# A change to a kernel

A Trainium2 kernel in raw Bass. Each change is traced through the code before it is run; then its result is given, and at the end why.

## The inputs

From the reference program:

~~~python
D_MODEL = 1024
BATCH = 1
SEQ = 1024
DEPTH = 1
D_CONV = 512
CONV_K = 3
N_HEADS = 8
HEAD_DIM = 64
D_ATTN = N_HEADS * HEAD_DIM
N_IDX_HEADS = 8
IDX_DIM = 64
TOPK_MAX = 256
Q_BLOCK = 128
N_BUCKETS = 32
MAX_EXACT = 16
MAX_DISTANCE = 128
D_FF = -(-8 * D_MODEL // (3 * 256)) * 256
EPS = 1e-6
PROJ_SIZES = (
    D_CONV, D_CONV, D_CONV,
    D_ATTN, HEAD_DIM, HEAD_DIM,
    N_IDX_HEADS * IDX_DIM, IDX_DIM,
    N_IDX_HEADS,
    D_MODEL, D_MODEL,
)
N_PROJ = int(sum(PROJ_SIZES))
PROJ_SPLITS = [int(v) for v in np.cumsum(PROJ_SIZES)[:-1]]
DEPTH_2 = 2
N_A = DEPTH_2 // 2
N_B = DEPTH_2 - N_A
EXPAND = 2
A_WIDTH = EXPAND * D_MODEL
POOL_WINDOWS = (2, 4, 8, 16)
N_POOL_GROUPS = len(POOL_WINDOWS)
GROUP_WIDTH = A_WIDTH // N_POOL_GROUPS
N_HEADS_2 = D_MODEL // HEAD_DIM
N_KV_HEADS = max(1, N_HEADS_2 // 8)
GQA_GROUPS = N_HEADS_2 // N_KV_HEADS
B_WIDTH = N_HEADS_2 * HEAD_DIM
WINDOW = 128
BLOCK = 128
NEG_INF = -1e30
_drawn_inputs = setup_inputs
def setup_inputs(seed=0):
    out = dict(first_inputs(seed))
    for name, value in second_inputs(seed + 1).items():
        if name != "x":
            out[name + "_2"] = value
    return out
def setup_inputs(seed=0):
    import zlib
    import numpy as np
    out = dict(_drawn_inputs(seed))
    spreads = {}
    factors = {'b_gate': 8.0,
     'g_ffn': 4.18,
     'g_final': 2.687,
     'norm_g_2': 4.14,
     'ada_b_2': 3.817,
     'a_scale_2': 3.036,
     'kv_norm_g_2': 8.0,
     'kv_ada_b_2': 8.0,
     'b_sinks_2': 37.023,
     'rel_bias_2': 3.197}
    for name, (base, spread) in spreads.items():
        noise = np.random.default_rng([zlib.crc32(name.encode()), seed]).standard_normal(out[name].shape)
        drawn = base * np.exp(spread * noise) if base else spread * noise
        out[name] = __import__('jax').numpy.asarray(drawn.astype(out[name].dtype))
    for name, factor in factors.items():
        out[name] = (out[name] * factor).astype(out[name].dtype)
    return out
~~~

## The kernel

This version passes the check below. Parts that the changes do not touch are left out, as marked.

~~~python
from contextlib import ExitStack
import numpy as np
import concourse.bass as bass
from concourse import mybir
F32 = mybir.dt.float32
FR = mybir.dt.float32r
ALU = mybir.AluOpType
ACT = mybir.ActivationFunctionType
AXX = mybir.AxisListType.X
S = 1024
NT = 8
T = 4096
# ... lines 13 to 25 left out
class Signal:
    def __init__(self, table, name, sem, step):
        self.table, self.name, self.sem, self.step, self.n = table, name, sem, step, 0
    def up(self, *events):
        self.n += self.step
        for event in events:
            self.table[event] = (self.name, self.n)
        return self.sem
class Ins:
    def then_inc(self, sem, n):
        return self
class Engine:
    def __init__(self, e):
        self.e, self.passed = e, {}
    def wait_ge(self, signal, n):
        if signal is not None and self.passed.get(signal.name, 0) < n:
            self.e.wait_ge(signal.sem, n)
            self.passed[signal.name] = n
    def matmul(self, *a, **k):
        return self.e.matmul(*a, **k) if self.e else Ins()
    def transpose(self, *a, **k):
        return self.e.transpose(*a, **k) if self.e else Ins()
    def activation(self, *a, **k):
        return self.e.activation(*a, **k) if self.e else Ins()
    def tensor_tensor(self, *a, **k):
        return self.e.tensor_tensor(*a, **k) if self.e else Ins()
    def scalar_tensor_tensor(self, *a, **k):
        return self.e.scalar_tensor_tensor(*a, **k) if self.e else Ins()
    def tensor_scalar(self, *a, **k):
        return self.e.tensor_scalar(*a, **k) if self.e else Ins()
    def tensor_copy(self, *a, **k):
        return self.e.tensor_copy(*a, **k) if self.e else Ins()
    def reciprocal(self, *a, **k):
        return self.e.reciprocal(*a, **k) if self.e else Ins()
# ... lines 60 to 69 left out
    def tensor_reduce(self, *a, **k):
        return self.e.tensor_reduce(*a, **k) if self.e else Ins()
    def dma_start(self, *a, **k):
        return self.e.dma_start(*a, **k) if self.e else Ins()
# ... lines 74 to 78 left out
class Half:
    def __init__(self, ap):
        self.ap, self.before, self.taken = ap, [], 0
class Blocks:
# ... lines 83 to 90 stand in the diff
        self.passes = 0
class Net:
    def __init__(self, nc, A, C, out, mem, known, dry):
        self.nc, self.A, self.C, self.out, self.mem, self.dry = nc, A, C, out, mem, dry
        (self.table, self.places, self.plan, self.unit_no, self.blocks, self.first, self.last, self.raw_of, self.raw_free,
         self.slot_of, self.slot_free, self.dropped, self.maker, self.reserved) = known
        self.by = "pool"
        self.sig = {}
        self.units = self.n_blocks = 0
    def tell(self, name, sem, step=1):
        self.sig[name] = Signal(self.table, name, sem, step)
        return self.sig[name]
    def at(self, *event):
        if self.dry:
            return None, 0
        name, n = self.table[event]
        return self.sig[name], n
    def sb(self, name, tile, cols=S, dt=F32, off=0, parts=128):
# ... lines 109 to 114 left out
    def dram(self, name, shape):
        if name not in self.mem:
            self.mem[name] = self.nc.dram_tensor(name, shape, F32)
        return self.mem[name].ap()
    def setup(self):
# ... lines 120 to 126 left out
        if "ps" not in self.mem:
            self.mem["ps"] = [self.nc.alloc_psum_tensor(f"ps{i}", [128, S], F32) for i in range(4)]
        self.halves = [Half(t[:, h * 512:h * 512 + 512]) for t in self.mem["ps"] for h in (0, 1)]
        self.pool4, self.takes = [0, 1, 2, 3], 0
# ... lines 131 to 135 left out
        self.ident = small("ident", 128)
        self.ones = small("ones", 128)
        self.flip = small("flip", 128)
        self.vec = small("vec", V_ALL)
# ... lines 140 to 180 left out
        self.X = [m(f"X{j}", 8 + j) for j in range(NT)]
        self.XO = [m(f"XO{j}", j) for j in range(NT)]
        self.B2 = self.seven("B2", {"B11": 8, "B21": 12, "T1": 16, "T2": 20, "T3": 24, "B22": 28, "T4": 32})
        self.B3 = self.seven("B3", {"B11": 16, "B21": 20, "T1": 24, "T3": 28, "T2": 32, "B22": 0, "T4": 4})
        self.mh = [m(f"mh{j}", 16 + j, FR) for j in range(8)]
# ... lines 186 to 191 stand in the diff
        self.GP = ([place(i, 2) for i in (4, 5)] + [place(16 + 8 * (g % 2) + i, 4) for g in range(4) for i in range(4)]
                   + self.G)
# ... lines 194 to 198 left out
        self.GA = [(m(f"gah{z}", z, FR), m(f"gal{y}", y, FR)) for z, y in gat]
        self.gz, self.gy = [m(f"gz{z}", z) for z, y in gat], [m(f"gy{y}", y) for z, y in gat]
# ... lines 201 to 219 stand in the diff
        self.gd = self.dram("gdist", [24, 384])
        self.cv = self.dram("cv", [512, S])
        self.gates = self.dram("gates", [2048, S])
# ... lines 223 to 227 left out
        half = lambda x: [x[:, 0:512], x[:, 512:1024]]
        five = lambda name, X: Norm(name, X, t[0], t[1], half(t[2]), half(t[3])[:1], half(t[3])[1:] + half(t[4]))
        self.n1 = Norm("n1", self.XT, None, t[1], None, half(t[3])[:1],
                       half(t[3])[1:] + half(t[4]) + half(t[0]) + half(t[2]))
        self.spare = [m(f"spare{i}", t) for i, t in enumerate((34, 35, 14, 15))]
# ... lines 233 to 239 stand in the diff
            return self.sb(f"{name}{n}{i}", MAIN + i, 512, dt, off)[:, :]
        return Blocks(name, *({block: [parts(t + i, off, dt, n) for i in range(4)] for block, t in tiles.items()}
                              for off, dt, n in ((0, FR, "h"), (2048, FR, "l"), (2048, F32, "s"))))
    def v(self, base):
        return lambda j: self.vec[:, base + j:base + j + 1]
    def g3(self, i):
        return lambda j: self.gs[:, 8 * i + j:8 * i + j + 1]
    def md(self, c):
        return lambda j: self.mod[:, c + j:c + j + 1]
    def g12s(self, j):
        return self.g12[:, j:j + 1]
    def take(self, e, key, wide=True, ring=None):
        self.takes += 1
        if ring is not None:
            place = [ring.pop(0)]
            ring.extend(place)
        elif wide:
            i = min(self.pool4, key=lambda i: max(h.taken for h in self.halves[2 * i:2 * i + 2]))
            place = self.halves[2 * i:2 * i + 2]
        else:
            place = [min((self.halves[2 * i + h] for i in self.pool4 for h in (0, 1)), key=lambda x: x.taken)]
        for half in place:
            for before in half.before:
                e.wait_ge(*self.at("free", before))
            half.before, half.taken = [key], self.takes
        self.places[key] = place[0].ap if len(place) == 1 else self.mem["ps"][i][:, :]
        return self.places[key]
    def ps(self, key):
        return self.places[key]
# ... lines 269 to 286 left out
    def w8(self, w, c0, n=128, k0=0, nk=8):
        src = w[k0:k0 + nk * 128, c0:c0 + n].rearrange("(k p) n -> p k n", p=128)
        return src, nk, n
    def add_raw(self, name, tile, after=()):
        self.raws.append([(name, self.sb(f"raw{name}", tile)), tuple(after)])
    def add_slot(self, tile, after=()):
# ... lines 293 to 330 left out
    def unit(self, key, w8):
        u = self.new_unit(key, w8)
        n = w8[1] * w8[2] // 2
        for c in (0, n):
            self.new_block("w", u, c, n, frees=(u,) if c else ())
        return u
    def pair(self, key, w0, w1):
        u = self.new_unit(key, w0)
        v = self.new_unit(key, w1)
        b0 = self.n_blocks
        kinds = ("A11", "s1", "s2", "s3", "A12", "s4", "A22")
        at = {kind: b0 + i for i, kind in enumerate(kinds)}
# ... lines 343 to 349 left out
    def pairs_begun(self, keys, w0s, w1s):
        us = [(self.new_unit(key, w0), self.new_unit(key, w1)) for key, w0, w1 in zip(keys, w0s, w1s)]
# ... lines 352 to 366 left out
    def sp_w(self, e, key, ahead=4):
        while self.n_sp < min((self.unit_no[key] if key is not None else 0) + ahead, len(self.plan)):
            u = self.n_sp
            src, nk, n = self.plan[u]
            for event in self.raw_free[u]:
                e.wait_ge(*self.at(*self.free_of(event)))
            name, raw = self.raw_of[u]
            e.dma_start(raw[:, 0:nk * n].rearrange("p (k n) -> p k n", k=nk), src).then_inc(
                self.sig[f"raw{name}"].up(("raw", u)), 16)
            self.n_sp += 1
    def act_w(self, e, key, ahead=6):
        while self.n_act < self.upto(key, ahead):
            b = self.n_act
            kind, u, c, n, pair = self.blocks[b]
            for event in self.slot_free[b]:
                e.wait_ge(*self.at(*event))
            e.wait_ge(*(self.at("raw", u) if kind == "w" else self.at("wsum", b)))
            src = self.raw_of[u][1][:, c:c + n] if kind == "w" else self.block_sum(b)
            e.activation(self.block_hi(b)[:, 0:n], src, ACT.Copy).then_inc(self.sig["whi"].up(("bhi", b)), 1)
            self.n_act += 1
    def block_sums(self, e, b, signal):
        kind, u, c, n, pair = self.blocks[b]
        u, v, at = pair
        r0, r1 = self.raw_of[u][1], self.raw_of[v][1]
        low, high = slice(0, 512), slice(512, 1024)
        for event in self.slot_free[b]:
# ... lines 393 to 412 left out
    def low_w(self, e, who, key, ahead, signal):
        end, at = self.upto(key, ahead), self.made_by[who]
# ... lines 415 to 436 left out
    def gemm(self, e, key, u, acts, halves=(0, 1), col0=0, m=128, hooks={}, end=True, wide=True):
# ... lines 438 to 465 left out
        half = self.halves[2 * i + h]
        for before in half.before:
            e.wait_ge(*self.at("free", before))
        self.takes += 1
        half.before, half.taken = [key], self.takes
        self.places[key] = self.mem["ps"][i][:, :]
        return self.places[key]
    def gemm2(self, e, keys, us, acts, h, m=(128, 128), hooks={}):
        outs = [self.take_half(e, key, i, h) for i, key in enumerate(keys)]
        c = slice(h * 512, h * 512 + 512)
        for k in range(NT):
            hi, lo, ready = acts[k]
# ... lines 478 to 499 left out
    def by_norm(self, nm, hi, lo, p=(0, 0)):
        return [(hi[k], lo[k], [[("nhi", nm.name, p[h], h, k), ("nlo", nm.name, p[h], h, k)] for h in (0, 1)])
                for k in range(NT)]
# ... lines 503 to 525 left out
    def pe_pair(self, e, key, w0, w1, B, hooks={}):
        u, at = self.pair(key, w0, w1)
# ... lines 528 to 536 left out
    def pe_begin(self, e, keys, ws, B, hooks={}):
        us = [self.new_unit((key, "begin"), w) for key, w in zip(keys, ws)]
        bs = [[self.new_block("w", u, 512 * half, frees=(u,) if half else ()) for u in us] for half in (0, 1)]
        for half, name in enumerate(("P1", "P2")):
# ... lines 541 to 546 left out
        for event in free:
# ... lines 548 to 550 left out
        vec, U, V = self.sig["vec"], o[:, 0:512], o[:, 512:1024]
# ... lines 552 to 562 left out
    def dve_c12(self, e, key, o, to, free=()):
        e.wait_ge(*self.at("U", key))
        e.wait_ge(*self.at("prod", key, "P3"))
        for event in free:
# ... lines 567 to 574 left out
    def act_square(self, e, nm, j, h, event):
# ... lines 576 to 596 left out
    def add_square(self, e, nm, a, h, j, signal):
        c = slice(h * 512, h * 512 + 512)
        acc = (nm.acc, nm.acc2)[a]
# ... lines 600 to 614 left out
    def pe_sums(self, e, nm, h):
        p = self.take(e, ("sums", nm.name, h), nm.two)
        for i in range(4):
            c = slice(h * 512 + i * 128, h * 512 + i * 128 + 128)
            e.wait_ge(*self.at("acc", nm.name, 0, h, 7))
            ins = e.matmul(p[:, i:i + 1], nm.acc[:, c], self.ones[:, 0:1], start=True, stop=True)
            if nm.two:
                e.wait_ge(*self.at("acc", nm.name, 1, h, 7))
                ins = e.matmul(p[:, 512 + i:513 + i], nm.acc2[:, c], self.ones[:, 0:1], start=True, stop=True)
        ins.then_inc(self.sig["prod"].up(("prod", "sums", nm.name, h)), 1)
    def r8s(self, nm, h):
        return self.r8[:, h * 16:h * 16 + (8 if nm.two else 4)]
    def dve_sums(self, e, nm, h, diagonal=True):
        p, r = self.ps(("sums", nm.name, h)), self.r8s(nm, h)
        vec = self.sig["vec"]
# ... lines 630 to 634 left out
            e.tensor_scalar(r[:, 4:8], r[:, 0:4], 1e-6, None, ALU.mult).then_inc(vec.up(("mean", nm.name, h, 1)), 1)
# ... lines 636 to 653 left out
    def act_sums(self, e, nm, h):
        r = self.r8s(nm, h)
        e.wait_ge(*self.at("mean", nm.name, h))
        e.activation(r, r, ACT.Sqrt).then_inc(self.sig["evac"].up(("root", nm.name, h)), 1)
    def pe_rstd(self, e, nm, h):
        p = self.ps(("sums", nm.name, h))
        for k in range(2 if nm.two else 1):
            i = h * (2 if nm.two else 1) + k
            e.wait_ge(*self.at("diag", nm.name, h, k))
            e.matmul(p[:, k * 512:k * 512 + 512], self.ones[:, :], nm.dg[i % len(nm.dg)], start=True, stop=True).then_inc(
                self.sig["prod"].up(("prod", "rstd", nm.name, h, k)), 1)
    def act_rstd(self, e, nm, h):
        c = slice(h * 512, h * 512 + 512)
        p = self.ps(("sums", nm.name, h))
        for k in range(2 if nm.two else 1):
            e.wait_ge(*self.at("prod", "rstd", nm.name, h, k))
            marks = [("r", nm.name, h, k)] + ([("free", ("sums", nm.name, h))] if k or not nm.two else [])
# ... lines 671 to 680 stand in the diff
            if j < NT:
                i = self.sc_place(nm, p, j)
                s = nm.sc[i % len(nm.sc)]
                e.wait_ge(*self.at("r", nm.name, h, 1 if nm.two else 0))
                if i >= len(nm.sc):
                    e.wait_ge(*self.at("scfree", nm.name, i - len(nm.sc)))
# ... lines 687 to 692 left out
                    self.sig["vec"].up(*marks), 1)
            k = j - 1
# ... lines 695 to 701 stand in the diff
                marks = ("nlo", nm.name, p, h, k), ("scfree", nm.name, i)
                if shift is None:
                    e.tensor_tensor(lo[k][:, c], s, hi[k][:, c].bitcast(F32), ALU.subtract).then_inc(
                        self.sig["vlo"].up(*marks), 1)
# ... lines 706 to 714 stand in the diff
            e.wait_ge(*self.at("scaled", nm.name, p, h, j))
            done = self.sig["ahi"].up
            if shift is not None and j % 2:
# ... lines 718 to 734 stand in the diff
                self.sig["plo"].up(("nlo", nm.name, p, h, j), ("scfree", nm.name, i)), 1)
            if j in hooks:
                hooks[j]()
    def act_square2(self, e, nm, j, h, event, first=()):
        c, i = slice(h * 512, h * 512 + 512), 8 * h + j
        e.wait_ge(*self.at(*event))
        for before in first if i < 4 else [("prod", "sq", nm.name, (i - 4) // 8, (i - 4) % 8)]:
            e.wait_ge(*self.at(*before))
        e.activation(nm.sq[i % 4], nm.X[j][:, c], ACT.Square).then_inc(self.sig["evac"].up(("sq", nm.name, h, j)), 1)
    def ps2(self, nm, h):
        return self.halves[2 * self.reserved["norm", nm.name][0] + h].ap
    def pe_square2(self, e, nm, h, j):
# ... lines 747 to 751 left out
        sq = nm.sq[(8 * h + j) % 4]
# ... lines 753 to 757 left out
        vec, r = self.sig["vec"], self.r8s(nm, h)
# ... lines 759 to 764 left out
        e.tensor_scalar(r[:, 4:8], r[:, 4:8], 1.0 / S, None, ALU.mult).then_inc(vec.up(("mean", nm.name, h, 1)), 1)
# ... lines 766 to 787 left out
        for event in events:
# ... lines 789 to 793 left out
    def dve_scale(self, e, nm, j, h, g, before=()):
        c = slice(h * 512, h * 512 + 512)
        r = self.ps2(nm, h) if nm.two else self.ps(("sums", nm.name, h))[:, 0:512]
        e.wait_ge(*self.at("prod", "rstd", nm.name, h, 1 if nm.two else 0))
        for event in before:
# ... lines 799 to 806 left out
    def block_low(self, e, B, block, i, src, shift=None):
        e.wait_ge(*self.at("sethi", B.name, block, i))
        done = self.sig["vlo"].up(("setlo", B.name, block, i))
        hi = B.hi[block][i].bitcast(F32)
# ... lines 811 to 815 left out
    def act_high(self, e, B, block, i, src, shift=None):
# ... lines 817 to 823 left out
    def dve_set0(self, e, nm, B, g, shift=lambda j: None, js=range(NT + 1)):
# ... lines 825 to 829 left out
    def act_set0(self, e, nm, B, shift=lambda j: None, js=range(NT)):
# ... lines 831 to 833 left out
    def dve_set1(self, e, nm, B, g, after, hooks={}, shift=None):
        vec = self.sig["vec"]
# ... lines 836 to 838 left out
        for event in after:
# ... lines 840 to 879 left out
    def act_set1(self, e, nm, B, after, hooks={}, shift=None):
        x1 = [nm.X[j][:, 512:1024] for j in range(NT)]
        for event in after:
# ... lines 883 to 893 left out
    def dve_times_norm(self, e, nm, h, g, js=range(NT)):
# ... lines 895 to 899 left out
    def sp_start(self, e):
        A, C, sig = self.A, self.C, self.sig
# ... lines 902 to 982 left out
        turned = lambda *tile: lambda: self.act_turned(e, *tile)
        def square():
            self.act_square1(e, 5)
            self.act_turned(e, 0, 6)
# ... lines 987 to 992 left out
        self.act_scaled(e, self.n1, 0, 0, self.ah, hooks={
            0: turned(0, 3), 1: turned(0, 4), 2: turned(0, 5), 3: square, 4: root, 5: turned(1, 0), 6: factor,
            7: turned(1, 2)})
        self.act_scaled(e, self.n1, 1, 1, self.ah, hooks={
            0: turned(1, 3), 1: turned(1, 4), 2: turned(1, 5), 3: turned(1, 6), 4: turned(1, 7),
            5: lambda: self.act_w(e, self.IQ0, 4)})
# ... lines 999 to 1001 left out
        vec, nm = self.sig["vec"], self.n1
        def square(i):
            e.wait_ge(*self.at("xn", i))
            if i >= 4:
                e.wait_ge(*self.at("sq1", {4: 0, 6: 2, 7: 4}[i]))
            k = {0: 2, 2: 3, 4: 2, 6: 3, 7: 2}[i]
            e.tensor_tensor_reduce(self.spare[k][:, :], self.xn[i][:, :], self.xn[i][:, :], 1.0, 0.0, ALU.mult, ALU.add,
                                   self.r8s(nm, i // 4)[:, i % 4:i % 4 + 1]).then_inc(vec.up(("sq1", i)), 1)
# ... lines 1010 to 1013 left out
            e.tensor_scalar(r, r, 1.0 / S, 1e-6, ALU.mult, ALU.add).then_inc(vec.up(("mean", nm.name, h)), 1)
# ... lines 1015 to 1030 left out
        e.tensor_copy(self.vec[:, :], self.ps("vec")[:, 0:V_ALL]).then_inc(vec.up(("vec",), ("free", "vec")), 1)
        square(4)
        e.wait_ge(*self.at("vec"))
        self.dve_scaled(e, nm, 0, 0, self.v(V_GMIX), self.al, self.ah, turned=True, hooks={
            1: lambda: square(6), 3: lambda: square(7), 4: lambda: mean(1), 5: lambda: rest(1)})
        self.dve_scaled(e, nm, 1, 1, self.v(V_GMIX), self.al, self.ah, turned=True)
    def pool_scaled1(self, e):
        self.pool_scaled(e, self.n1, 0, 0, self.al, self.ah)
    def pe_first_two(self, e, keys, w8s, hi, lo, nm, p, m=(128, 128), hooks=None, turns=False, rstd=True):
        us = [self.unit(k, w) for k, w in zip(keys, w8s)]
        acts = self.by_norm(nm, hi, lo, p)
        if turns:
            for h in (0, 1):
                self.gemm2(e, keys, us, acts, h, m, hooks[h])
            return
        for i in range(2):
            hooks = {} if not rstd else {1: lambda: self.pe_rstd(e, nm, 1)} if i else {5: lambda: self.pe_sums(e, nm, 1)}
            self.gemm(e, keys[i], us[i], acts, (0,), m=m[i], hooks=hooks, end=False)
        for i in range(2):
            self.gemm(e, keys[i], us[i], acts, (1,), m=m[i])
# ... lines 1051 to 1053 left out
        turned = lambda *tiles: lambda: self.pe_rest(e, *tiles)
# ... lines 1055 to 1060 left out
        for half in self.halves[0:4]:
# ... lines 1062 to 1087 left out
        for event in self.norm1_over():
# ... lines 1089 to 1099 left out
        for event in after:
# ... lines 1101 to 1110 left out
        for event in self.norm1_over():
# ... lines 1112 to 1126 left out
        for event in self.norm1_over():
# ... lines 1128 to 1158 left out
        ps = [self.take(e, key, W > 512) for key in keys]
# ... lines 1160 to 1176 left out
        vec = self.sig["vec"]
# ... lines 1178 to 1191 left out
        for b0 in range(2, NT, 2):
# ... lines 1193 to 1208 left out
        for event in self.norm1_over():
# ... lines 1210 to 1369 left out
        for event in after:
# ... lines 1371 to 1431 left out
        tiles = sorted(self.pool4, key=lambda i: max(x.taken for x in self.halves[2 * i:2 * i + 2]))
# ... lines 1433 to 1440 left out
    def parts1(self, b):
        W = (b + 1) * 128
# ... lines 1443 to 1450 left out
    def act_attend(self, e):
        def norm(n, late=True):
            if n % 2 and not (late and n < 4):
                W, L = (self.ITEMS1[n][0] + 1) * 128, self.LA[n % 7]
# ... lines 1455 to 1470 left out
        def exps(n, late=True):
            if late and n < self.EARLY:
                return
            W, L = (self.ITEMS1[n][0] + 1) * 128, self.LA[n % 7]
# ... lines 1475 to 1507 left out
    def dve_attend(self, e):
        vec = self.sig["vec"]
# ... lines 1510 to 1548 left out
        def turned(n):
# ... lines 1550 to 1569 left out
    def pool_attend(self, e):
# ... lines 1571 to 1586 left out
        def norm(n, late=True):
            if n % 2 == 0 and not (late and n < self.EARLY):
                W, L = (self.ITEMS1[n][0] + 1) * 128, self.LA[n % 7]
# ... lines 1590 to 1636 left out
        for event in self.ATTENDED:
# ... lines 1638 to 1656 left out
        vec = self.sig["vec"]
# ... lines 1658 to 1675 left out
        for event in self.ATTENDED:
# ... lines 1677 to 1688 left out
    def pe_by_halves(self, e, name, ws, acts, nk, n, middle, makers={}, each=None):
# ... lines 1690 to 1700 left out
    def half_units(self, e, name, n, per_unit, per_tile=None, middle={}):
        for h in range(2):
            for j in range(NT):
                if per_unit is not None and 128 * j % n == 0:
                    per_unit(e, (name, "w", h, j))
                if per_tile is not None:
# ... lines 1707 to 1713 stand in the diff
        for event in before:
            e.wait_ge(*self.at(*event))
        marks = ("sum", nm.name, h, j), ("free", (name, h, j))
        if gate is None:
            e.tensor_tensor(X[:, c], X[:, c], p, ALU.add).then_inc(self.sig["vec"].up(*marks), 1)
# ... lines 1719 to 1725 stand in the diff
        W = self.A["w_out"][0]
        self.reserve(("sq", "n2"))
        self.pe_by_halves(e, "out", lambda j: self.w8(W, 128 * j), acts, 8, 128,
                          {1: lambda: self.pe_sums(e, self.n2, 0), 2: lambda: self.pe_rstd(e, self.n2, 0)},
                          {(1, 2): "dve", (1, 5): "dve"})
    def sp_out(self, e):
        def spill(h, j):
            c = slice(h * 512, h * 512 + 512)
            e.wait_ge(*self.at("sum", "n2", h, j))
# ... lines 1735 to 1749 left out
        for event in self.branch_over():
# ... lines 1751 to 1764 left out
    def pe_down(self, e, name, g, W, rows, tiles, places, hooks={}):
        nk = len(tiles)
        n = 1024 // nk
        acts = self.made(*zip(*places), [[("ghi", name, f), ("glo", name, f)] for f in tiles])
# ... lines 1769 to 1774 left out
    def pe_ffn(self, e):
        A, B = self.A, self.B2
# ... lines 1777 to 1779 left out
        keys = [("ff", 0), ("ff", 1)]
# ... lines 1781 to 1794 left out
    def pe_ada(self, e, f):
# ... lines 1796 to 1798 left out
        p, acc = self.take(e, ("ada", g), False), self.ada_acc[g % 2]
# ... lines 1800 to 1839 left out
        for event in self.down_free(f):
# ... lines 1841 to 1853 left out
    def act_ffn(self, e):
        B = self.B2
# ... lines 1856 to 1911 left out
    def dve_ffn(self, e):
        B, vec = self.B2, self.sig["vec"]
        o = [self.hidden_place(f)[1] for f in (0, 1)]
        keys = [("ff", 0), ("ff", 1)]
# ... lines 1916 to 1965 left out
        for i, (sc, gv) in enumerate(((8, V_NORM), (32, V_NORM + 8), (56, V_KVG))):
# ... lines 1967 to 1998 left out
        A, g, k = self.A, c // 8, c % 8
        w, col = ((A["ada_w_2"][0], g), (A["ada_w_2"][1], g - 3), (A["kv_ada_w_2"], g - 6))[min(g // 3, 2)]
        for event in [("adasum", c - 2)] if c >= 2 else self.set_done(self.B2):
# ... lines 2002 to 2005 left out
        vec = self.sig["vec"]
# ... lines 2007 to 2028 left out
        tiles = self.group(5)
        acts = self.made(*zip(*(self.GP[f] for f in tiles)), [[("ghi", "down", f), ("glo", "down", f)] for f in tiles])
        W = self.A["w_ffn_down"][0]
        self.reserve(("norm", "n3"))
        def squares(h, j):
            for i in {(1, 0): (6, 7), (1, 1): ()}.get((h, j), (8 * h + j - 2,)):
                if i >= 0:
                    self.pe_square2(e, self.n3, i // 8, i % 8)
# ... lines 2037 to 2074 left out
        A, B = self.A, self.B3
        Wi, Wo = A["a_w_in_2"][0], A["a_w_out_2"][0]
        ws = [[self.w8(Wi, c + 128 * t) for t in range(16)] for c in (0, 2048)]
        keys = [("uz", 0), ("uz", 1)]
# ... lines 2079 to 2101 left out
        us = [self.unit(("y", 4 * g + k), self.w8(W, 128 * k, 256, nk=4)) for k in (0, 2)]
# ... lines 2103 to 2169 left out
        B, evac, ahi = self.B3, self.sig["evac"], self.sig["ahi"]
# ... lines 2171 to 2252 left out
    def dve_pool(self, e):
        B, vec = self.B3, self.sig["vec"]
        keys = [("uz", 0), ("uz", 1)]
# ... lines 2256 to 2368 left out
    POOL_TMP = (("zstored", 14), ("zstored", 15), ("plo", 15), ("ystored", 11))
    def pe_keys(self, e):
# ... lines 2371 to 2383 stand in the diff
                self.pe_flip(e, "t2%d" % (j // 2 - 3), self.T2[j // 2 - 3])
            if j == 12:
# ... lines 2386 to 2411 stand in the diff
                self.sp_queries(e, 0)
            if j >= 2:
                self.sp_w(e, ("b", j))
# ... lines 2415 to 2428 left out
    def b_tmp_free(self, e, i):
# ... lines 2430 to 2433 left out
        else:
            e.wait_ge(*self.at("nlo", "n4", 3, 1, 6))
            e.wait_ge(*self.at("nlo", "n4", 3, 1, 7))
# ... lines 2437 to 2464 stand in the diff
            if j == 10:
# ... lines 2466 to 2469 left out
            if j == 12:
                e.wait_ge(*self.at("zv2"))
                e.wait_ge(*self.at("prod", "v2t"))
                for kv in (0, 1):
                    for hi, of in self.v2_blocks(kv, 0):
                        e.activation(hi, of(self.ps("v2t")), ACT.Copy).then_inc(self.sig["ahi"].up(("v2hi", kv)), 1)
# ... lines 2476 to 2494 left out
    def v2(self, kv, low, blk, odd):
# ... lines 2496 to 2505 left out
    def v2_blocks(self, kv, low):
# ... lines 2507 to 2509 left out
        yield rows(self.vc[:, c:c + 128 * n])[:, :, 64:128], lambda p: rows(p[:, 0:128 * n])[:, :, 64 * kv:64 * kv + 64]
        if n == 7:
            yield self.vend[:, 64:128], lambda p: p[:, 896 + 64 * kv:960 + 64 * kv]
# ... lines 2513 to 2526 stand in the diff
        for j in range(8):
            hi, lo = (i for i, _, _ in self.b_tiles(j))
            e.wait_ge(*self.at("bcopy", j))
            self.b_tmp_free(e, lo)
            e.scalar_tensor_tensor(out=self.tmpr[lo % 5][:, :], in0=self.ps(("b", j)), scalar=0.125,
                                   in1=self.tmpr[hi % 5][:, :].bitcast(F32), op0=ALU.mult, op1=ALU.subtract).then_inc(
# ... lines 2533 to 2541 left out
    def pool_keys(self, e):
        for event in self.POOL_TMP:
            e.wait_ge(*self.at(*event))
# ... lines 2545 to 2556 stand in the diff
                name = "t2%d" % kv
                T = self.T2[kv][:, :].rearrange("p (h c) -> p h c", h=8)
# ... lines 2559 to 2562 left out
                e.affine_select(out=T, in_=T, compare_op=ALU.is_gt, fill=NEG, base=0, pattern=[[0, 8], [1, 256]],
                                channel_multiplier=-1).then_inc(self.sig["gps"].up(("t2", kv)), 1)
# ... lines 2565 to 2574 left out
    QZ = ("prod", ("b", 15))
# ... lines 2576 to 2581 left out
    def pe_window(self, e):
# ... lines 2583 to 2621 left out
        tiles = sorted(self.pool4, key=lambda i: max(x.taken for x in self.halves[2 * i:2 * i + 2]))
# ... lines 2623 to 2625 left out
    def sp_window(self, e):
        def zload(m):
            e.wait_ge(*(self.at("z2lo", m - 1) if m else self.at("prod", "v2")))
# ... lines 2629 to 2634 left out
        def fetch(n):
            j, m = self.ITEMS2[n]
            if m:
                return
# ... lines 2639 to 2647 stand in the diff
    def act_window(self, e):
        def exps(n):
# ... lines 2650 to 2657 left out
            e.activation(es, es, ACT.Exp).then_inc(self.sig["evac"].up(("exp2", n)), 1)
        def turned(n):
            e.wait_ge(*(self.at("pv2", n - 2) if n >= 2 else self.at(*self.QZ)))
# ... lines 2661 to 2710 left out
    def pool_window(self, e):
# ... lines 2712 to 2724 left out
        def total(n):
# ... lines 2726 to 2740 left out
    def pe_final(self, e):
        self.pe_turn_out_wait = None
        acts = [(self.o2h[j], self.o2l[j], [[("z2hi", 2 * j + 1), ("z2lo", 2 * j + 1)]] * 2) for j in range(NT)]
        W = self.A["b_w_out_2"][0]
# ... lines 2745 to 2970 left out
~~~

## The check

Each version is built for the chip and then run in the instruction-level simulator with its race detector on. The run must end, and the outputs must be finite and agree with the reference within bounds. A version can fail by a data race, a semaphore race, a deadlock, NaN or inf, wrong values, a read of memory that it has not written, or a refusal by the build. The simulator fills memory that was never written with NaN and refuses most reads of bytes that still belong to an earlier tile. The race detector takes semaphore waits and drains, with what follows from them, as order. Queue order serves between TensorE's matmuls and transposes, except in the row-tile case below; on another engine it does not order a compute instruction's write after an earlier compute instruction's read, whatever the distance. It also counts as data races, when nothing orders them, two engines on one PSUM bank and 32-partition quadrant, reads included; two matmuls from different row tiles of one tiling mode into one bank and quadrant; and two Pool instructions in which different Q7 cores both read or both write the same 16 partitions, the cores being counted from each operand's start partition. A wait on an engine's compute instruction covers its earlier compute instructions. Most reads of SBUF or PSUM bytes last written under another tensor's name are refused, padding included.

## Change 1, to the kernel above

~~~diff
--- before.py
+++ after.py
@@ -83,8 +83,8 @@
     def __init__(self, name, hi, lo, f32):
         self.name, self.hi, self.lo, self.f32 = name, hi, lo, f32
 class Norm:
-    def __init__(self, name, X, acc, R, sq, dg, sc, acc2=None, g1=None, direct=False):
-        self.direct = direct
+    def __init__(self, name, X, acc, R, sq, dg, sc, acc2=None, g1=None, direct=False, order=None):
+        self.direct, self.order = direct, order
         self.name, self.X, self.acc, self.R, self.acc2, self.g1 = name, X, acc, R, acc2, g1
         self.sq, self.dg, self.sc = sq, dg, sc
         self.two = g1 is not None
@@ -186,6 +186,8 @@
         self.ml = [m(f"ml{j}", 24 + j, FR) for j in range(8)]
         self.bh = [m(f"bh{j}", 16 + j, FR) for j in range(NT)]
         self.bl = [m(f"bl{j}", 24 + j, FR) for j in range(NT)]
+        self.bh2 = [m(f"bh2{j}", i, FR) for j, i in enumerate((4, 5, 6, 7, 0, 1, 16, 17))]
+        self.bl2 = [m(f"bl2{j}", i, FR) for j, i in enumerate((32, 33, 34, 35, 2, 3, 18, 19))]
         gtile = [32, 33, 34, 35, 0, 1, 2, 3, 4, 5, 6, 7]
         self.G = [(m(f"gh{i}", 32 + i, FR), m(f"gl{i}", 2 + i, FR)) for i in range(4)]
         place = lambda i, d: (m(f"gp{i}", i, FR), m(f"gq{i}", i + d, FR))
@@ -201,19 +203,19 @@
         self.ada = [m(f"ada{i}", 4 + i) for i in range(2)]
         self.ada_acc = [m(f"adacc{i}", 6 + i) for i in range(2)]
         self.dg2 = m("dg2", 1)
-        self.kx0, self.kx1, self.vt = m("kx0", 4), m("kx1", 33), m("vt", 34)
+        self.kx0, self.kx1, self.vt = m("kx0", 28), m("kx1", 29), m("vt", 30)
         self.K2 = [(m(f"k2h{i}", 8 + 2 * i, FR), m(f"k2l{i}", 9 + 2 * i, FR)) for i in range(2)]
         self.vc = m("v2c", 12, FR, cols=4096)
         self.vend = self.sb("v2e", 51, 192, FR, 2048)
         self.nsk = self.sb("nsk", 51, 16, F32, 2816)
-        self.T2 = [m(f"t2{i}", 2 * i, cols=2048) for i in range(2)]
+        self.T2 = [m(f"t2{i}", 24 + 2 * i, cols=2048) for i in range(2)]
         self.pt2 = [(m(f"p2h{i}", 16 + i, FR), m(f"p2l{i}", 18 + i, FR)) for i in range(2)]
-        self.qb = [(m(f"q2h{i}", (5, 20)[i], FR), m(f"q2l{i}", (6, 21)[i], FR)) for i in range(2)]
-        otile = [24, 25, 26, 27, 28, 29, 30, 4, 31, 32, 35, 22, 23, 7, 33, 34]
+        self.qb = [(m(f"q2h{i}", 20 + i, FR), m(f"q2l{i}", 22 + i, FR)) for i in range(2)]
+        otile = [*range(8), *range(28, 36)]
         self.o2h = [m(f"o2h{j}", otile[j], FR) for j in range(8)]
         self.o2l = [m(f"o2l{j}", otile[8 + j], FR) for j in range(8)]
         self.zs = self.sb("zs", 51, 512)
-        self.Y = [m(f"Y{j}", 16 + j if j < 6 else j - 6) for j in range(NT)]
+        self.Y = [m(f"Y{j}", 16 + j) for j in range(NT)]
         self.os = [m(f"os{i}", 8 + i) for i in range(4)]
         self.gfull = m("gfull", 12)
         self.xd = self.dram("xd", [S, S])
@@ -233,7 +235,9 @@
         self.n2 = Norm("n2", self.XO, t[0], None, None, half(t[3])[:1], None, direct=True)
         self.n3 = Norm("n3", self.X, None, None, half(t[1]) + half(t[3]), half(m("dg3", 6)) + half(t[4]), None, None,
                        self.v(V_GFIN))
-        self.n4 = five("n4", self.X)
+        self.n4 = Norm("n4", self.X, None, t[1], half(t[2]), half(t[3])[:1], half(t[3])[1:] + half(t[4]) + half(t[0]),
+                       order=[(p, j) for p, n in ((0, range(8)), (2, range(4)), (1, range(8)), (2, range(4, 8)), (3, range(8)))
+                              for j in n])
         self.n5 = five("n5", self.Y)
     def seven(self, name, tiles):
         def parts(i, off, dt, n):
@@ -671,10 +675,48 @@
             e.activation((nm.R, nm.acc2)[k][:, c], p[:, k * 512:k * 512 + 512], ACT.Copy).then_inc(
                 self.sig["evac"].up(*marks), 1)
     def sc_place(self, nm, p, j):
-        return 8 * p + j
+        return nm.order.index((p, j)) if nm.order else 8 * p + j
+    def act_square1n(self, e, nm, h, j):
+        c, i = slice(h * 512, h * 512 + 512), 8 * h + j
+        e.wait_ge(*self.at("sum", nm.name, h, j))
+        if i >= 2:
+            e.wait_ge(*self.at("prod", "sq", nm.name, (i - 2) // 8, (i - 2) % 8))
+        e.activation(nm.sq[i % 2], nm.X[j][:, c], ACT.Square).then_inc(self.sig["evac"].up(("sq", nm.name, h, j)), 1)
+    def pe_square1n(self, e, nm, h, j):
+        p = self.ps(("sums", nm.name, h)) if j else self.take(e, ("sums", nm.name, h), False)
+        e.wait_ge(*self.at("sq", nm.name, h, j))
+        self.takes += 1
+        for half in self.halves:
+            if half.before == [("sums", nm.name, h)]:
+                half.taken = self.takes
+        sq = nm.sq[(8 * h + j) % 2]
+        for i in range(4):
+            c = 4 * j + i
+            ins = e.matmul(p[:, c:c + 1], sq[:, 128 * i:128 * i + 128], self.ones[:, 0:1], start=True, stop=True)
+        ins.then_inc(self.sig["prod"].up(("prod", "sq", nm.name, h, j)), 1)
+    def dve_sums1n(self, e, nm, h):
+        vec, r = self.sig["vec"], self.r8s(nm, h)
+        e.wait_ge(*self.at("prod", "sq", nm.name, h, 7))
+        e.tensor_reduce(r, self.ps(("sums", nm.name, h))[:, 0:32].rearrange("p (j i) -> p i j", i=4), AXX, ALU.add).then_inc(
+            vec.up(("total", nm.name, h)), 1)
+        e.wait_ge(*self.at("total", nm.name, h))
+        e.tensor_scalar(r, r, 1.0 / S, 1e-6, ALU.mult, ALU.add).then_inc(vec.up(("mean", nm.name, h)), 1)
+        e.wait_ge(*self.at("root", nm.name, h))
+        e.reciprocal(r, r).then_inc(vec.up(("rstd", nm.name, h)), 1)
+        if h:
+            e.wait_ge(*self.at("prod", "rstd", nm.name, 0, 0))
+        e.wait_ge(*self.at("rstd", nm.name, h))
+        e.tensor_tensor(nm.dg[0].rearrange("p (t c) -> p t c", t=4),
+                        self.ident[:, :].unsqueeze(1).to_broadcast([128, 4, 128]),
+                        r.unsqueeze(2).to_broadcast([128, 4, 128]), ALU.mult).then_inc(
+            vec.up(("diag", nm.name, h, 0)), 1)
     def lows(self, p, j, shift):
         return "plo" if j % 2 else "vlo"
-    def dve_scaled(self, e, nm, p, h, g, lo, hi, shift=None, after=(), turned=False, hooks={}):
+    def dve_scaled(self, *a, hooks={}, **k):
+        for j in self.dve_steps(*a, **k):
+            if j in hooks:
+                hooks[j]()
+    def dve_steps(self, e, nm, p, h, g, lo, hi, shift=None, after=(), turned=False, tiles=None):
         c = slice(h * 512, h * 512 + 512)
         r = (nm.acc2 if nm.two else nm.R)[:, c]
         for j in range(NT + 1):
@@ -695,7 +737,7 @@
             if k >= 0 and k % 2 == 0:
                 i = self.sc_place(nm, p, k)
                 s = nm.sc[i % len(nm.sc)]
-                for event in after:
+                for event in tiles(k) if tiles else after:
                     e.wait_ge(*self.at(*event))
                 e.wait_ge(*self.at("scaled", nm.name, p, h, k))
                 e.wait_ge(*self.at("nhi", nm.name, p, h, k))
@@ -706,9 +748,12 @@
                 else:
                     e.scalar_tensor_tensor(out=lo[k][:, c], in0=s, scalar=shift(k), in1=hi[k][:, c].bitcast(F32),
                                            op0=ALU.add, op1=ALU.subtract).then_inc(self.sig["vlo"].up(*marks), 1)
+            yield j
+    def act_scaled(self, *a, hooks={}, **k):
+        for j in self.act_steps(*a, **k):
             if j in hooks:
                 hooks[j]()
-    def act_scaled(self, e, nm, p, h, hi, shift=None, after=(), hooks={}):
+    def act_steps(self, e, nm, p, h, hi, shift=None, after=(), tiles=None):
         c = slice(h * 512, h * 512 + 512)
         for j in range(NT):
             s = nm.sc[self.sc_place(nm, p, j) % len(nm.sc)]
@@ -718,17 +763,16 @@
                 e.activation(s, s, ACT.Identity, bias=shift(j)).then_inc(
                     self.sig["evac"].up(("shifted", nm.name, p, h, j)), 1)
                 e.wait_ge(*self.at("shifted", nm.name, p, h, j))
-            for event in after:
+            for event in tiles(j) if tiles else after:
                 e.wait_ge(*self.at(*event))
             if shift is not None and j % 2 == 0:
                 e.activation(hi[j][:, c], s, ACT.Identity, bias=shift(j)).then_inc(done(("nhi", nm.name, p, h, j)), 1)
             else:
                 e.activation(hi[j][:, c], s, ACT.Copy).then_inc(done(("nhi", nm.name, p, h, j)), 1)
-            if j in hooks:
-                hooks[j]()
-    def pool_scaled(self, e, nm, p, h, lo, hi, hooks={}):
+            yield j
+    def pool_scaled(self, e, nm, p, h, lo, hi, hooks={}, tiles=range(NT)):
         c = slice(h * 512, h * 512 + 512)
-        for j in range(1, NT, 2):
+        for j in tiles[1::2]:
             i = self.sc_place(nm, p, j)
             e.wait_ge(*self.at("nhi", nm.name, p, h, j))
             e.tensor_tensor(lo[j][:, c], nm.sc[i % len(nm.sc)], hi[j][:, c].bitcast(F32), ALU.subtract).then_inc(
@@ -1707,7 +1751,7 @@
                     per_tile(h, j)
                 if h == 1 and j in middle:
                     middle[j]()
-    def dve_update(self, e, nm, name, h, j, before, gate=None):
+    def dve_update(self, e, nm, name, h, j, before, gate=None, squares=True):
         c, X = slice(h * 512, h * 512 + 512), nm.X[j]
         p = self.ps((name, h, j))
         e.wait_ge(*self.at("prod", (name, h, j), h))
@@ -1719,7 +1763,7 @@
         else:
             e.scalar_tensor_tensor(out=X[:, c], in0=p, scalar=gate(j), in1=X[:, c], op0=ALU.mult,
                                    op1=ALU.add).then_inc(self.sig["vec"].up(*marks), 1)
-        if not nm.two:
+        if not nm.two and squares:
             self.dve_square(e, nm, j, h)
     def pe_out(self, e):
         acts = self.made(self.mh, self.ml, [[("mhi", j), ("mlo", j)] for j in range(NT)])
@@ -2371,13 +2415,20 @@
         acts = self.made(*zip(*(self.GA[t] for t in range(12, 16))),
                          [[("ghi", "pool", t), ("glo", "pool", t)] for t in range(12, 16)])
         W = self.A["a_w_out_2"][0]
+        n4 = self.n4
+        square = lambda h, j: lambda: self.pe_square1n(e, n4, h, j)
+        def squares(h, j):
+            for i in {(1, 0): (6, 7), (1, 1): ()}.get((h, j), (8 * h + j - 2,)):
+                if i >= 0:
+                    self.pe_square1n(e, n4, i // 8, i % 8)
         self.pe_by_halves(e, "pl", lambda j: self.w8(W, 128 * j, 256, k0=1536, nk=4), acts, 4, 256,
-                          {1: lambda: self.pe_sums(e, self.n4, 0), 2: lambda: self.pe_rstd(e, self.n4, 0)})
-        self.pe_first_two(e, ("k2", "v2"), [self.w8(self.A["w_kv_2"], 128 * i) for i in range(2)], self.bh, self.bl,
-                          self.n4, (0, 1))
+                          {1: lambda: self.pe_rstd(e, n4, 0)}, each=squares)
+        self.pe_halves_of_two(e, ("k2", "v2"), [self.w8(self.A["w_kv_2"], 128 * i) for i in range(2)],
+                              self.by_norm(n4, self.bh, self.bl, (0, 1)),
+                              ({1: square(1, 6), 3: square(1, 7)}, {1: lambda: self.pe_rstd(e, n4, 1)}))
         Wb = self.A["b_w_in_2"][0]
-        self.pe_first_two(e, (("b", 0), ("b", 1)), [self.w8(Wb, 128 * i) for i in range(2)], self.bh, self.bl, self.n4,
-                          (2, 3), rstd=False)
+        h = self.by_norm(n4, self.bh2, self.bl2, (2, 3))
+        self.pe_halves_of_two(e, (("b", 0), ("b", 1)), [self.w8(Wb, 128 * i) for i in range(2)], h)
         h = self.by_norm(self.n4, self.bh, self.bl, (2, 3))
         for j in range(16):
             if j in (6, 8):
@@ -2386,26 +2437,34 @@
                 self.pe_values_pads(e, "v2t", self.vt, ("vt",))
             if j >= 2:
                 self.gemm(e, ("b", j), self.unit(("b", j), self.w8(Wb, 128 * j)), h)
+    def pe_halves_of_two(self, e, keys, w8s, acts, hooks=({}, {})):
+        us = [self.unit(k, w) for k, w in zip(keys, w8s)]
+        for i in range(2):
+            self.gemm(e, keys[i], us[i], acts, (0,), hooks=hooks[i], end=False)
+        for i in range(2):
+            self.gemm(e, keys[i], us[i], acts, (1,))
+    def b_place_free(self, j):
+        return [self.POOL_OUT] if j < 6 else [("prod", "v2")]
     POOLED = ("prod", ("pool", 2, 7))
     POOL_OUT = ("prod", ("pl", 1, 7), 1)
     def sp_keys(self, e):
         self.half_units(e, "pl", 256, self.sp_w)
         self.sp_w(e, "k2")
         self.sp_w(e, "v2")
-        e.wait_ge(*self.at("kx", 1))
-        e.dma_start(self.kx0[64:128, :], self.kx0[0:64, :]).then_inc(self.sig["kx0"].up(("kxt", 0)), 16)
-        e.dma_start(self.kx1[0:64, :], self.kx1[64:128, :]).then_inc(self.sig["kx1"].up(("kxt", 1)), 16)
-        self.sp_w(e, ("b", 0))
-        self.sp_w(e, ("b", 1))
         for j in range(NT):
             for h in (0, 1):
                 e.wait_ge(*self.at("sum", "n4", h, j))
             e.dma_start(self.xs[j * 128:j * 128 + 128, :], self.X[j][:, :]).then_inc(
                 self.sig[f"xs{j}"].up(("xs", j)), 16)
+        self.sp_w(e, ("b", 0))
+        self.sp_w(e, ("b", 1))
+        e.wait_ge(*self.at("kx", 1))
+        e.dma_start(self.kx0[64:128, :], self.kx0[0:64, :]).then_inc(self.sig["kx0"].up(("kxt", 0)), 16)
+        e.dma_start(self.kx1[0:64, :], self.kx1[64:128, :]).then_inc(self.sig["kx1"].up(("kxt", 1)), 16)
         for j in range(16):
             if j == 3:
                 e.wait_ge(*self.at("gst"))
-                e.wait_ge(*self.at(*self.POOL_OUT))
+                e.wait_ge(*self.at("prod", "v2"))
                 for kv in range(2):
                     self.sp_table(e, f"t2{kv}", self.T2[kv], 8 + 8 * kv)
             if j == 10:
@@ -2437,28 +2496,45 @@
     def act_keys(self, e):
         for event in self.POOL_TMP:
             e.wait_ge(*self.at(*event))
-        def second():
-            self.act_rstd(e, self.n4, 0)
-            self.act_scaled(e, self.n4, 0, 0, self.bh, self.md(48), [self.POOLED])
-        self.half_units(e, "pl", 256, self.act_w,
-                        lambda h, j: self.act_square(e, self.n4, j, h, ("sum", "n4", h, j)),
-                        {1: lambda: self.act_sums(e, self.n4, 0), 2: second})
-        self.act_w(e, "k2", 4)
+        n4 = self.n4
+        for j in range(NT):
+            if j % 2 == 0:
+                self.act_w(e, ("pl", "w", 0, j))
+            self.act_square1n(e, n4, 0, j)
+        self.act_w(e, ("pl", "w", 1, 0))
+        self.act_square1n(e, n4, 1, 0)
+        self.act_sums(e, n4, 0)
+        self.act_square1n(e, n4, 1, 1)
+        self.act_rstd(e, n4, 0)
+        self.act_w(e, ("pl", "w", 1, 2))
+        square = lambda j: lambda: self.act_square1n(e, n4, 1, j)
+        def four():
+            self.act_w(e, ("pl", "w", 1, 4))
+            self.act_square1n(e, n4, 1, 4)
+        def six():
+            self.act_w(e, ("pl", "w", 1, 6))
+            self.act_square1n(e, n4, 1, 6)
+        self.act_scaled(e, n4, 0, 0, self.bh, self.md(48), [self.POOLED],
+                        hooks={0: square(2), 2: square(3), 3: four, 5: square(5), 7: six})
+        self.act_square1n(e, n4, 1, 7)
+        b0 = self.act_steps(e, n4, 2, 0, self.bh2, self.md(24), tiles=self.b_place_free)
+        next(b0)
+        self.act_sums(e, n4, 1)
+        for j in range(1, 4):
+            next(b0)
+        self.act_rstd(e, n4, 1)
         self.act_w(e, "v2", 4)
-        self.act_sums(e, self.n4, 1)
-        self.act_rstd(e, self.n4, 1)
-        self.act_scaled(e, self.n4, 1, 1, self.bh, self.md(48), [self.POOLED])
-        self.act_scaled(e, self.n4, 2, 0, self.bh, self.md(24), [("prod", "v2", 0)])
-        e.wait_ge(*self.at("prod", "k2"))
-        e.wait_ge(*self.at(*self.POOL_OUT))
+        self.act_scaled(e, n4, 1, 1, self.bh, self.md(48), [self.POOLED])
+        for j in b0:
+            pass
+        self.act_w(e, ("b", 0), 4)
+        self.act_scaled(e, n4, 3, 1, self.bh2, self.md(24), tiles=self.b_place_free)
+        e.wait_ge(*self.at("prod", "v2"))
         e.activation(self.kx0[0:64, :], self.ps("k2")[0:64, :], ACT.Copy).then_inc(self.sig["evac"].up(("kx", 0)), 1)
         e.activation(self.kx1[64:128, :], self.ps("k2")[64:128, :], ACT.Copy).then_inc(
             self.sig["evac"].up(("kx", 1), ("free", "k2")), 1)
-        e.wait_ge(*self.at("prod", "v2"))
         e.activation(self.vt[:, :], self.ps("v2"), ACT.Copy).then_inc(self.sig["evac"].up(("vt",), ("free", "v2")), 1)
-        self.act_w(e, ("b", 0), 4)
         self.act_w(e, ("b", 1), 4)
-        self.act_scaled(e, self.n4, 3, 1, self.bh, self.md(24), [("prod", "v2")])
         for j in range(16):
             if j in (6, 8):
                 self.act_flip(e, "t2%d" % (j // 2 - 3), self.T2[j // 2 - 3])
@@ -2513,14 +2589,26 @@
     def dve_keys(self, e):
         for event in self.POOL_TMP:
             e.wait_ge(*self.at(*event))
-        self.half_units(e, "pl", 256, None,
-                        lambda h, j: self.dve_update(e, self.n4, "pl", h, j, [("px", j, 2)], self.md(16)), {
-            1: lambda: self.dve_sums(e, self.n4, 0),
-            2: lambda: self.dve_scaled(e, self.n4, 0, 0, self.g3(2), self.bl, self.bh, self.md(48), [self.POOLED])})
-        self.dve_sums(e, self.n4, 1)
-        self.dve_scaled(e, self.n4, 1, 1, self.g3(2), self.bl, self.bh, self.md(48), [self.POOLED])
-        self.dve_scaled(e, self.n4, 2, 0, self.g3(1), self.bl, self.bh, self.md(24), [("prod", "v2", 0)])
-        self.dve_scaled(e, self.n4, 3, 1, self.g3(1), self.bl, self.bh, self.md(24), [("prod", "v2")])
+        n4 = self.n4
+        update = lambda h, j: self.dve_update(e, n4, "pl", h, j, [("px", j, 2)], self.md(16), squares=False)
+        later = lambda j: lambda: update(1, j)
+        for j in range(NT):
+            update(0, j)
+        update(1, 0)
+        self.dve_sums1n(e, n4, 0)
+        update(1, 1)
+        self.dve_scaled(e, n4, 0, 0, self.g3(2), self.bl, self.bh, self.md(48), [self.POOLED],
+                        hooks={0: later(2), 2: later(3), 3: later(4), 5: later(5), 7: later(6)})
+        update(1, 7)
+        b0 = self.dve_steps(e, n4, 2, 0, self.g3(1), self.bl2, self.bh2, self.md(24), tiles=self.b_place_free)
+        next(b0)
+        self.dve_sums1n(e, n4, 1)
+        for j in range(1, 4):
+            next(b0)
+        self.dve_scaled(e, n4, 1, 1, self.g3(2), self.bl, self.bh, self.md(48), [self.POOLED])
+        for j in b0:
+            pass
+        self.dve_scaled(e, n4, 3, 1, self.g3(1), self.bl2, self.bh2, self.md(24), tiles=self.b_place_free)
         for j in range(NT):
             e.wait_ge(*self.at("xs", j))
         e.tensor_scalar(self.nsk[:, :], self.sk[:, :], -1.0, None, ALU.mult).then_inc(self.sig["vec"].up(("nsk",)), 1)
@@ -2545,12 +2633,13 @@
         self.half_units(e, "pl", 256, self.pool_w, None,
                         {2: lambda: self.pool_scaled(e, self.n4, 0, 0, self.bl, self.bh)})
         self.pool_w(e, "k2", 4)
+        self.pool_scaled(e, self.n4, 2, 0, self.bl2, self.bh2, tiles=range(4))
         self.pool_w(e, "v2", 4)
         self.pool_scaled(e, self.n4, 1, 1, self.bl, self.bh)
-        self.pool_scaled(e, self.n4, 2, 0, self.bl, self.bh)
+        self.pool_scaled(e, self.n4, 2, 0, self.bl2, self.bh2, tiles=range(4, 8))
         self.pool_w(e, ("b", 0), 4)
+        self.pool_scaled(e, self.n4, 3, 1, self.bl2, self.bh2)
         self.pool_w(e, ("b", 1), 4)
-        self.pool_scaled(e, self.n4, 3, 1, self.bl, self.bh)
         for j in range(16):
             if j in (6, 8):
                 kv = j // 2 - 3
@@ -2639,9 +2728,7 @@
             if j == 0:
                 zload(0)
                 return
-            if j == 1:
-                e.wait_ge(*self.at(*self.QZ))
-            else:
+            if j > 1:
                 e.wait_ge(*self.at("prod", ("s2", 4 * j - 5)))
             self.sp_queries(e, j)
         pipeline(32, [(5, stored_low), (-5, fetch)])
~~~

### Trace

1. Inventory, in diff order.
- `Norm` gains `order`.
- `bh2` is placed on tiles 4,5,6,7,0,1,16,17 and `bl2` on 32,33,34,35,2,3,18,19.
- `kx0`, `kx1`, `vt` move to 28, 29, 30. `T2` moves to 24..27. `qb`, `otile` and `Y` move.
- `n4` loses `acc`, gets two `sq` halves, one `dg` half, five `sc` halves and an order.
- `sc_place` uses that order. New routines include `act_square1n`, `pe_square1n` and `dve_sums1n`.
- `dve_scaled` and `act_scaled` become wrappers over generators with per-tile waits. `pool_scaled` takes `tiles`.
- `dve_update` gains `squares`.
- `pe_keys`, `sp_keys`, `act_keys`, `dve_keys` and `pool_keys` are reordered. `sp_window` loses the `QZ` wait at j == 1.

2. Ring of `sc`. The list is `half(t[3])[1:] + half(t[4]) + half(t[0])`, so 1 + 2 + 2 = 5 slots. The order gives (0,j) = 0..7, (2,0..3) = 8..11, (1,j) = 12..19, (2,4..7) = 20..23, (3,j) = 24..31. Does the DVE issue in this order? It runs pass 0, `next(b0)` once and then three times (j = 0..3), pass 1, the rest of `b0`, then pass 3. For (1,0), i = 12 waits scfree 7, tile (0,7), from Pool. For (1,1), i = 13 waits scfree 8, tile (2,0), whose low is done at DVE step 1. For (1,3), i = 15 waits scfree 10, tile (2,2), done at step 3. For (1,4), i = 16 waits scfree 11, tile (2,3), from Pool with `tiles=range(4)`, whose `[1::2]` is 1, 3. The ring does not stall.

3. Squares and sums. `act_square1n` for i = 8 waits on prod sq 6, and for i = 9 on prod sq (0,7). The `squares` hook of PE issues 6 and 7 at (1,0), nothing at (1,1), then at (1,2) index 8 + 2 - 2 = 8, up to index 13 at (1,7). The k2 hooks add (1,6) and (1,7). Every square 0..15 occurs once. Each uses four one-column matmuls into columns 4j..4j+3, 32 in all, and `dve_sums1n` reduces `[:, 0:32]` with `p (j i) -> p i j` into four sums. The shape is right.

4. Can the half-0 chain deadlock? DVE updates (1,0) and waits for prod sq (0,7). ACT squares (0,7) before its `act_sums`. PE reaches that square at (1,0) before `pe_rstd` at middle 1. `diag` needs only `root`, from ACT after square (1,0), which waits on sum (1,0), already produced. The order is acyclic. In half 1, squares (1,6) and (1,7) sit in the k2 hooks, and k2's h = 0 gemm needs only pass 0 results. ACT's square 7 waits on sum (1,7), updated by DVE right after pass 0. It also closes.

5. `dg[0]` has one slot. For h = 1 the DVE waits `("prod","rstd",nm.name,0,0)` before overwriting it, so the first rstd matmul has finished reading. That wait closes the reuse.

6. Places of `bh2`/`bl2`. For j < 6 the event is `POOL_OUT`, the last pl matmul, which covers earlier PE reads of the pooled operands. For j = 6, 7 it is `("prod","v2")`, since tiles 16..19 are bh0..bh3, read by k2 and v2. ACT's write of bh26 and the low writes both wait there (the Pool low follows through its `nhi` wait). Against k2 and v2 these writes are ordered.

7. What does PE read next? The new lines are `h = self.by_norm(n4, self.bh2, self.bl2, (2, 3))` and `self.pe_halves_of_two(e, (("b", 0), ("b", 1)), ..., h)`. For b0 and b1 the operands are right. Immediately after them stands the unchanged line `h = self.by_norm(self.n4, self.bh, self.bl, (2, 3))`, and the loop then runs `self.gemm(e, ("b", j), self.unit(...), h)` for j = 2..15. So fourteen projections still take `bh`/`bl`, though passes 2 and 3 are written only to `bh2`/`bl2` by `act_scaled(e, n4, 3, 1, self.bh2, ...)`, `b0` and their DVE and Pool partners. Does any line copy them back to `bh`? The printed producer hunks have none, and the tiles below rule it out.

8. Contents at ("b", 2), k = 0. The operand is `bh[0]`, tensor `bh0`, tile 16. Tile 16 was last written as `bh26`, j = 6 of `bh2`. Is that write before the read on every schedule? b0 and b1 consume all eight k of both halves, so PE has waited for `nhi n4 2 0 6` and `nhi n4 3 1 6`, and b2 follows on the same queue. Thus the write has landed before the b2 matmul reads the bytes under the name `bh0`. The same holds for bh1 under `bh27`, bh2 under `bl26`, bh3 under `bl27`. This matmul's read of bytes last written under another tensor's name is refused. This is certain. The middle of `gemm` is left out, but its operands are these acts.

9. Later consequences of the same line. `bl[4]`, tile 28, is now kx0. ACT writes it after `prod v2`. Its DMA to partitions 64..127 is unordered with the b2 read at k = 4. `T2` DMAs at j == 3 go to tiles 24..27, that is bl0..bl3, waiting there for `gst` and `prod v2`, while PE may be in b3 or later. Those would be data races. In program order on PE the k = 0 read of `bh0` precedes the read of `bl4`, so the name refusal comes before the kx0 race can be completed by its second access. Were both ignored, projections 2..15 would carry the md(48) normalisation instead of md(24) and the values would be wrong.

10. Remaining places. `sp_keys` stores X after both sums, and later PE work does not depend on a reversed wait. kx waits come after xs and the b0/b1 weights, which need no kx. For `sp_window`, the deciding lines of `sp_queries` are left out. `T2` at 24..27 is disjoint from the new `qb` 20..23, `pt2` 16..19 and `otile` 0..7 and 28..35.

11. Weighing. The new norm chain holds up. The stale rebinding of `h` is met at the first matmul of ("b", 2) on every schedule, as a read of tile 16 now belonging to `bh26`. The races on tiles 28 and 24..27 come slightly later. The forecast is a refused read of another tile's data, with a data race as the nearest alternative.

Verdict before the run: it reads memory that it has not written, or goes out of bounds (chance of passing: 3 in 100).

### Result

The version read memory that it had not written, or went out of bounds.

~~~text
RuntimeError: Attempt to read data for sbuf tensor bh0_374 (id: 331) accessed memory that's potentially conflicting with
  - bh26_396 (line 111, 
~~~

## Trying a fix

Steps 7 and 8 found this. The message's `bh0_374` is the operand of `("b", 2)`, and the conflicting `bh26_396` is `bh2`'s seventh tile, both on tile 16. The message is cut after "line 111,". PE needs `h` to stay on `bh2` and `bl2`; copying back would meet `kx0` and `T2`.

~~~diff
--- before.py
+++ after.py
@@ -2430,5 +2430,4 @@
         h = self.by_norm(n4, self.bh2, self.bl2, (2, 3))
         self.pe_halves_of_two(e, (("b", 0), ("b", 1)), [self.w8(Wb, 128 * i) for i in range(2)], h)
-        h = self.by_norm(self.n4, self.bh, self.bl, (2, 3))
         for j in range(16):
             if j in (6, 8):
~~~

With the rebinding gone, all sixteen projections read the tiles that passes 2 and 3 wrote. Nothing on PE reads `bh` or `bl` after `v2`, so the waits on `("prod", "v2")` also cover the new `kx0`, `kx1`, `vt` and `T2` places. No count or space changes. The remaining risk is a fault the refusal hid: a weight-ahead count around `act_rstd` for half 1, or a wait in left-out lines such as `b_tmp_free` or `sp_queries`. Chance of passing: 83 in 100.

The patched version passed the check.

The run confirms the forecast: the refusal is gone, and no fault of the left-out weight waits, `b_tmp_free` or `sp_queries` showed in the simulator; the patched version was not run on a chip. The patch cures the fault. It adds no wait and gives up no part of the change. The doubts about those left-out lines were guesses, marked as risks, and no other printed place needs mending.

## Why change 1 failed

The deciding rule is the check's: most reads of bytes last written under another tensor's name are refused, and this matmul operand's read is one of them. Before the change, passes 2 and 3 were written to `bh`/`bl` themselves, so the line that bound `h` to them named both the right data and the last writer of those tiles.

A chip has no names, but would multiply k = 0 of `b2` by the k = 6 tile of `bh2`. By the code the output would be wrong with no error raised; not run.

The trace in hindsight. The trace's forecast was right, and steps 7 and 8 decided it.

Step 9 is false in "would carry the md(48) normalisation instead of md(24)". By `b2`, tiles 16..19 already hold `bh26`, `bh27`, `bl26`, `bl27`, so at most `bh4`..`bh7` among the high parts are still the md(48) ones.

Step 9's kx0 and `T2` races were not reached; the patched version no longer reads `bl` there and does not have them. Whether left-out weight waits ordered them in the failing version is open. Step 4 assumed the hook order inside the left-out `pe_by_halves`. The patched version's pass settles the ring, `dg[0]` and square-chain doubts for the simulator.

To carry over. When operands are moved to new tensors and their old tiles are reused, check every later binding of the operand list in the consumer, unchanged context lines included, against the tensors that the producers now write.
